# A change to a kernel

A Trainium2 kernel in raw Bass for eight cores. Each change is traced through the code before it is run; then its result is given, and at the end why.

## The inputs

From the reference program:

~~~python
D_MODEL = 1024
BATCH = 8
SEQ = 2048
DEPTH = 4
N_META = 16
MIX_W = D_MODEL
ATT_W = MIX_W // 2
REC_W = MIX_W - ATT_W
ATT_HEAD_DIM = 64
N_ATT_HEADS = ATT_W // ATT_HEAD_DIM
N_REC_BLOCKS = 8
REC_BLOCK = REC_W // N_REC_BLOCKS
CONV_WIDTH = 4
RG_C = 8.0
D_FF = 4 * D_MODEL
Q_BLOCK = 128
NORM_EPS = 1e-6
D_IN = 3 * ATT_W + N_ATT_HEADS + 2 * REC_W
def setup_inputs(seed: int = 0) -> dict:
    key = jax.random.key(seed)
    ks = jax.random.split(key, 24)
    f32 = jnp.float32
    L = DEPTH
    nrm = lambda k, shape, s: (jax.random.normal(k, shape, f32) * s)
    x = jax.random.normal(ks[0], (BATCH, SEQ, D_MODEL), f32)
    meta = nrm(ks[1], (N_META, D_MODEL), 1.0)
    attn_norm_g = 1.0 + nrm(ks[2], (L, D_MODEL), 0.02)
    w_in = nrm(ks[3], (L, D_MODEL, D_IN), D_MODEL ** -0.5)
    b_f = jax.random.uniform(ks[4], (L, N_ATT_HEADS), f32, 1.0, 5.0)
    conv_w = nrm(ks[5], (L, CONV_WIDTH, REC_W), CONV_WIDTH ** -0.5)
    conv_b = nrm(ks[6], (L, REC_W), 0.02)
    w_gate_a = nrm(ks[7], (L, N_REC_BLOCKS, REC_BLOCK, REC_BLOCK), REC_BLOCK ** -0.5)
    b_gate_a = nrm(ks[8], (L, REC_W), 0.02)
    w_gate_x = nrm(ks[9], (L, N_REC_BLOCKS, REC_BLOCK, REC_BLOCK), REC_BLOCK ** -0.5)
    b_gate_x = nrm(ks[10], (L, REC_W), 0.02)
    u = jax.random.uniform(ks[11], (L, REC_W), f32, 0.9, 0.999)
    a_base = u ** (1.0 / RG_C)
    lru_L = jnp.log(a_base) - jnp.log1p(-a_base)
    attn_out_g = 1.0 + nrm(ks[12], (L, ATT_W), 0.02)
    rec_out_g = 1.0 + nrm(ks[13], (L, REC_W), 0.02)
    w_out = nrm(ks[14], (L, MIX_W, D_MODEL), (MIX_W * 2 * DEPTH) ** -0.5)
    mlp_norm_g = 1.0 + nrm(ks[15], (L, D_MODEL), 0.02)
    w_up = nrm(ks[16], (L, D_MODEL, D_FF), D_MODEL ** -0.5)
    w_down = nrm(ks[17], (L, D_FF, D_MODEL), (D_FF * 2 * DEPTH) ** -0.5)
    final_g = 1.0 + nrm(ks[18], (D_MODEL,), 0.02)
    return {"x": x, "meta": meta, "attn_norm_g": attn_norm_g, "w_in": w_in,
            "b_f": b_f, "conv_w": conv_w, "conv_b": conv_b,
            "w_gate_a": w_gate_a, "b_gate_a": b_gate_a,
            "w_gate_x": w_gate_x, "b_gate_x": b_gate_x, "lru_L": lru_L,
            "attn_out_g": attn_out_g, "rec_out_g": rec_out_g, "w_out": w_out,
            "mlp_norm_g": mlp_norm_g, "w_up": w_up, "w_down": w_down,
            "final_g": final_g}
~~~

## The kernel

This version passes the check below. Parts that the changes do not touch are left out, as marked.

~~~python
import numpy as np
import concourse.bass as bass
import concourse.mybir as mybir
from concourse.bass_utils import run_bass_kernel_spmd
F32 = mybir.dt.float32
BF16 = mybir.dt.bfloat16
AF = mybir.ActivationFunctionType
ALU = mybir.AluOpType
DEPTH = 4
T = 2064
S = 2048
D = 1024
# ... lines 13 to 17 left out
TT = [(0, 512), (512, 512), (1024, 512), (1536, 384), (1920, 144)]
BACK = (4, 3, 2, 1, 0)
KT = [(128 * i, 128) for i in range(16)] + [(2048, 16)]
# ... lines 21 to 23 left out
class Count:
    def __init__(self, nc, name, keys, step=1):
        self.sem = nc.alloc_semaphore(name)
        self.step = step
        self.at = {}
# ... lines 29 to 33 left out
    def up(self, key):
        self.done += self.step
        assert self.at[key] == self.done, (key, self.at[key], self.done)
        return self.sem, self.step
# ... lines 38 to 44 left out
    def wait_ge(self, sem, val):
        if self.had.get(sem.name, 0) < val:
            self.had[sem.name] = val
            self.e.wait_ge(sem, val)
# ... lines 49 to 126 left out
def att_order():
    slots, fill, first = [], {}, {}
    for J in BACK:
        first[J] = len(slots)
        keys = [i for i, (k0, _) in enumerate(KT) if k0 < sum(TT[J])]
        if J == 4:
            keys = [tuple(keys[i:i + 2]) for i in range(0, len(keys), 2)]
        else:
            keys = [(i,) for i in keys]
# ... lines 136 to 163 stand in the diff
    if k0 < t0:
        return 0, 0
    return k0 - t0, nk
UNITS = []
# ... lines 168 to 174 left out
UIDX = {k: i for i, k in enumerate(UNITS)}
# ... lines 176 to 178 left out
for _j, (_l, _name, _g, _u) in enumerate(UNITS):
# ... lines 180 to 192 left out
def build():
    nc = bass.Bass("TRN2", target_bir_lowering=False)
    nl = DEPTH
# ... lines 196 to 203 left out
    hsp = nc.dram_tensor("hsp", [5, 128, 4096], F32, kind="Internal").ap()
# ... lines 205 to 209 left out
    HQ = sb("HQ", [128, 8 * T], F32)
    H = [HQ[:, 8 * t0:8 * (t0 + n)].rearrange("p (c t) -> p c t", t=n) for t0, n in TT]
    Q = [HQ[:, 8 * t0:8 * t0 + 4 * n].bitcast(BF16).rearrange("p (h t) -> p h t", t=n) for t0, n in TT]
    K = [HQ[:, 8 * t0 + 4 * n:8 * t0 + 8 * n].bitcast(BF16).rearrange("p (h t) -> p h t", t=n) for t0, n in TT]
    ZT = sb("ZT", [128, 8, T], BF16)
    HID = sb("HID", [128, 8, T], BF16)
    HIDf = HID.rearrange("p c t -> p (c t)")
# ... lines 217 to 235 left out
    PSA = nc.alloc_psum_tensor("ps", [128, 8, 512], F32).ap()
    PS = [PSA[:, i] for i in range(8)]
    off = [0]
    def take(shape, dtype):
        n = int(np.prod(shape[1:]))
        nb = (n * (4 if dtype == F32 else 2) + 31) // 32 * 32
        assert off[0] + nb <= arena_bytes, (off[0], nb, arena_bytes)
        a = ARENA[:, off[0] // 4:(off[0] + nb) // 4]
        off[0] += nb
        if dtype != F32:
            a = a.bitcast(dtype)
        a = a[:, 0:n]
        return a.rearrange("p (a b) -> p a b", b=shape[2]) if len(shape) == 3 else a
    STL = [take([128, 1024], F32) for _ in range(2)]
    off[0] = 0
    RX = take([128, 4, 515], F32)
    RC = take([128, 4, 512], F32)
    RCB = take([128, 4, 512], BF16)
    RSQ = take([128, 4, 512], BF16)
    RRS = take([128, 512], F32)
# ... lines 256 to 262 stand in the diff
    RL = [take([128, 512], F32) for _ in range(4)]
    FSQ = [take([128, 512], BF16) for _ in range(3)]
    FRS = take([128, 512], F32)
    MRf = MR.rearrange("p c t -> p (c t)").bitcast(F32)
    STO = [MRf[:, 1024 * i:1024 * i + 1024] for i in range(2)]
    FY = [MRf[:, 2048 + 1024 * i:3072 + 1024 * i].rearrange("p (c t) -> p c t", t=128) for i in range(2)]
# ... lines 269 to 275 stand in the diff
    FP = [FPa[:, k] for k in range(3)]
    V = HIDf[:, 0:17 * 768].rearrange("p (i c) -> p i c", c=768)
    Vh = HIDf[:, 0:17 * 768].rearrange("p (i a b d) -> p i a b d", a=4, b=3, d=64)
    C = lambda name, keys, step=1: Count(nc, name, keys, step)
    layers = range(nl)
# ... lines 281 to 284 left out
    HSP = [C("s_hsp%d" % j, layers, 16) for j in range(5)]
    HRE = [C("s_hre%d" % j, layers, 16) for j in range(5)]
    FQK = C("s_fqk", layers, 16 * 10)
    FON = C("s_fones", [0], 16 * 8)
    FSP = C("s_fsp", layers, 16 * 2)
    GL = [C("s_gate%d" % i, [l for l in layers if l % 2 == i], 16 * 17) for i in range(2)]
# ... lines 291 to 300 left out
    NIDX = {k: i for i, k in enumerate(norms)}
    NA = C("s_nrm_act", [(m, kc) for m in norms for kc in (range(10) if m[1] == 0 else (8, 9))])
# ... lines 303 to 315 left out
    KVD = C("s_v_dve", [(l, i) for l in layers for i in range(17) if i % 2 == 1])
    KFP = C("s_f_pe", [(l, ti) for l in layers for ti in range(5)])
    KFA = C("s_f_act", [(l, ti) for l in layers for ti in range(6)])
    KFD = C("s_f_dve", [(l, k) for l in layers for k in ("c", "p0", "d0", "p1", "d1", "p2")])
# ... lines 320 to 336 stand in the diff
    KUD = C("s_up_dve", [(l,) + k for l in layers for k in ups])
    UPS = list(UPI)
    dns = [(l, g) + k for l in layers for g in range(4) for k in down_order(l, g)]
    DNI = {k: i for i, k in enumerate(dns)}
# ... lines 341 to 349 left out
        t0, n = TT[ti]
        return [(t0 // 128 + b, t0 + 128 * b, min(128, n - 128 * b)) for b in range((n + 127) // 128)]
    def last_of(unit):
# ... lines 353 to 361 left out
        if name == "up":
            return KUP[l, g, u, 1, 0]
        return KDP[l, g, u, 1, 0 if g < 3 else 4]
    def weights(eng, l, name, g, u):
        j = UIDX[l, name, g, u]
        eng.wait_ge(*WL[WSLOT[j]][j])
        return WB[WSLOT[j]]
    def hready(eng, l, which, kc, t0, n):
# ... lines 370 to 375 left out
        elif which == 1:
            eng.wait_ge(*KPD[l, win_of(t0), kc])
        else:
            eng.wait_ge(*KDD[l - 1, 3, kc // 2, kc % 2, win_of(t0)])
# ... lines 380 to 386 stand in the diff
    def blocks_upto(ti):
        return blocks_of(ti)[-1][0]
    def pool():
        e = Once(nc.gpsimd)
# ... lines 391 to 395 left out
        for a, sg, how in ((neg_bf, -1, ALU.is_gt), (id_f, 1, ALU.is_equal), (id_bf, 1, ALU.is_equal)):
            e.wait_ge(*CONST[10])
            nc.gpsimd.affine_select(out=a, in_=a, pattern=[[sg, 128]], compare_op=how, fill=0.0,
# ... lines 399 to 418 left out
        def load_gates(l):
# ... lines 420 to 423 left out
            sem = GL[i].up(l)[0]
            for q in range(2):
                for dst, srcw in ((GA[i], w_ga), (GX[i], w_gx)):
                    for nn in range(4):
                        nc.gpsimd.dma_start(out=dst[64 * q:64 * q + 64, nn, 64 * q:64 * q + 64],
                                            in_=srcw[l, 2 * nn + q]).then_inc(sem, 16)
            nc.gpsimd.dma_start(out=WF[i], in_=w_in[l, :, 1536:1544].rearrange("(kc p) c -> p kc c", p=128)).then_inc(sem, 16)
        load_gates(0)
        load_units(NWB)
        for l in layers:
# ... lines 434 to 437 left out
            if l + 1 < nl:
# ... lines 439 to 444 left out
            if l + 1 < nl:
                load_units(UIDX[l + 1, "xr", 0, 0] + NWB)
    def sp():
        e = Once(nc.sync)
        def load_params(l):
            i = l % 2
# ... lines 451 to 457 stand in the diff
            for j, (t0, n) in enumerate(TT):
                if l == 0:
                    e.wait_ge(*LA_[blocks_upto(j)])
# ... lines 461 to 463 left out
                nc.sync.dma_start(out=hsp[j, :, 0:8 * n], in_=HQ[:, 8 * t0:8 * (t0 + n)]).then_inc(*HSP[j].up(l))
        def gate_rows(l):
            sem = FQK.up(l)[0]
# ... lines 467 to 472 left out
            nc.sync.dma_start(out=fk[3:6].rearrange("k h t -> h k t"), in_=FPa).then_inc(FSP.sem, 16)
            e.wait_ge(*FSP[l])
            for j, (t0, n) in enumerate(TT):
                e.wait_ge(*HSP[j][l])
# ... lines 477 to 488 stand in the diff
                e.wait_ge(*LT[i - 2, 1])
            nc.sync.dma_start(out=STL[i % 2][0:n, :], in_=hin[t0:t0 + n, :]).then_inc(*HIN[i % 2].up(i))
        e.wait_ge(*CONST.all)
        sem = FON.up(0)[0]
        for dst, src in ((fq[3:6], ones_bf), (fk[0:3], mones_bf)):
            rows = dst.rearrange("k h t -> (k h t)").rearrange("(r c) -> r c", c=128)
            for r0, nr in ((0, 128), (128, 128), (256, 128), (384, 3)):
                nc.sync.dma_start(out=rows[r0:r0 + nr], in_=src[0:nr, :]).then_inc(sem, 16)
# ... lines 497 to 503 stand in the diff
        for b, (t0, n) in enumerate(KT):
            e.wait_ge(*KS0[b])
            e.wait_ge(*KS1[b])
# ... lines 507 to 512 left out
    def pe():
        e = Once(nc.tensor)
        mm_ = nc.tensor.matmul
        e.wait_ge(*CONST.all)
        def norm(m):
            l, which, j = m
            n = TT[j][1]
            ps = PS[norm_bank(m)]
            if which == 0 and l > 0 and j < 2:
                e.wait_ge(*KUA[UPS[160 * l - 1]])
            elif which == 0 and j >= 2:
                e.wait_ge(*NA[(l, which, j - 2), 8])
            for kc in range(8):
                if which == 0:
                    e.wait_ge(*NA[m, kc])
# ... lines 528 to 531 left out
        def zready(l, which, t0, n):
            e.wait_ge(*ND[(l, which, win_of(t0 + n - 1)), 7])
        for i, (t0, n) in enumerate(KT):
# ... lines 535 to 548 left out
        for l in layers:
            par = l % 2
            def xy(step, n, c):
# ... lines 552 to 555 left out
                if k < 2 and l == 0:
                    e.wait_ge(*NA[(0, 0, 4 - k), 8])
# ... lines 558 to 567 left out
            def gate(n, c):
# ... lines 569 to 581 left out
                else:
                    e.wait_ge(*KUA[UPS[160 * l - 1]])
# ... lines 584 to 594 left out
            def fill(it):
# ... lines 596 to 610 left out
                else:
                    _, w_, u, mm, ti = it
# ... lines 613 to 616 left out
                    x.then_inc(*KQP.up((l, w_, u, mm, ti)))
# ... lines 618 to 667 left out
            def scores(t):
                _, J, p, keys = ITEMS[t]
                ps2 = PSA[:, 2 * (t % 2):2 * (t % 2) + 2]
                n = TT[J][1]
                for z, i in enumerate(keys):
                    k0, nk = KT[i]
                    q0, nd = att_cols(J, i)
                    w = win_of(k0)
                    k0 -= TT[w][0]
                    for ab in range(2):
                        h = 2 * p + ab
                        ps = ps2[0:nk, z, ab * n:ab * n + n] if J == 4 else ps2[0:nk, ab, 0:n]
                        x = mm_(ps[:, q0:n], lhsT=K[w][0:70, h, k0:k0 + nk], rhs=Q[J][0:70, h, q0:n], start=True, stop=(nd == 0))
                        if nd > 0:
                            x = mm_(ps[:, q0:q0 + nd], lhsT=id_bf[:, 0:nk], rhs=neg_bf[:, 0:nd], start=False, stop=True)
                x.then_inc(*KSP.up((l, t)))
            def attnorm(t):
                J = ITEMS[t][1]
                n = TT[J][1]
                e.wait_ge(*KOD[l, GRP.index((J, 3)), 1])
                for c in range(4):
                    x = mm_(PS[2 * (t % 2)][:, 0:n], lhsT=ones_bf, rhs=ASQ[:, c, 0:n], start=(c == 0), stop=(c == 3))
                x.then_inc(*KSP.up((l, t)))
            def values(t):
                _, J, p, keys = ITEMS[t]
# ... lines 693 to 726 stand in the diff
                elif t >= 2 and ITEMS[t - 2][0] == "n":
                    e.wait_ge(*KNA[l, ITEMS[t - 2][1]])
                if ITEMS[t][0] == "s":
                    scores(t)
                elif ITEMS[t][0] == "n":
                    attnorm(t)
                if t >= 2 and ITEMS[t - 2][0] == "s":
# ... lines 734 to 759 stand in the diff
                    w = weights(e, l, "dn", g, u)
                    e.wait_ge(*KUD[l, g, 3, 1, ti])
                    if k - 160 * l < 4:
                        e.wait_ge(*NA[(l, 1, 0), 8])
                    else:
                        e.wait_ge(*KDD[dns[k - 4]])
                    for kc in range(8):
# ... lines 767 to 773 stand in the diff
    def pe_finish(e, ti):
        t0, n = TT[ti]
        for kc in range(8):
# ... lines 777 to 779 left out
            elif kc == 0:
                e.wait_ge(*KUA[UPS[-1]])
            nc.tensor.matmul(PS[3][:, 0:n], lhsT=ones_bf, rhs=FSQ[(8 * ti + kc) % 3][:, 0:n], start=(kc == 0), stop=(kc == 7)).then_inc(
                *KSS.up((ti, kc)))
        for b, tb, nb in blocks_of(ti):
            for g in range(2):
                q = 2 * b + g
                p3 = PS[q % 3].rearrange("p (a b) -> p a b", b=128)
# ... lines 788 to 796 left out
    def act():
        e = Once(nc.scalar)
        act_ = nc.scalar.activation
        e.wait_ge(*CONST.all)
        def norm(m):
            l, which, j = m
            t0, n = TT[j]
            for kc in range(8):
# ... lines 805 to 807 left out
                act_(out=NSQ[:, kc, 0:n], in_=H[j][:, kc, :], func=AF.Square).then_inc(*NA.up((m, kc)))
            normexp(m)
        def normexp(m):
            l, which, j = m
            n = TT[j][1]
            e.wait_ge(*NP[m])
            if NIDX[m] > 0:
                e.wait_ge(*ND[norms[NIDX[m] - 1], 7])
            act_(out=NRS[:, 0:n], in_=PS[norm_bank(m)][:, 0:n], func=AF.Ln, bias=EPSB, scale=1.0 / D).then_inc(*NA.up((m, 8)))
            e.wait_ge(*NA[m, 8])
            act_(out=NRS[:, 0:n], in_=NRS[:, 0:n], func=AF.Exp, scale=-0.5).then_inc(*NA.up((m, 9)))
        for i, (t0, n) in enumerate(KT):
# ... lines 820 to 822 left out
            act_(out=H[w][:, 0:4, t0 - TT[w][0]:t0 - TT[w][0] + n], in_=ps3[:, :, 0:n], func=AF.Copy).then_inc(*LA_.up(i))
# ... lines 824 to 826 left out
        for l in layers:
            par = l % 2
            PP = PPt[par]
# ... lines 830 to 832 left out
            act_(out=SM[:, 16:20], in_=PP[:, 28:32], func=AF.Exp, scale=-1.0).then_inc(*KRA.up((l, "sp1")))
            e.wait_ge(*KRA[l, "sp1"])
            act_(out=SM[:, 16:20], in_=SM[:, 16:20], func=AF.Ln, bias=1.0).then_inc(*KRA.up((l, "sp2")))
            def xcopy(n, c):
# ... lines 837 to 842 left out
                else:
                    e.wait_ge(*KUD[UPS[160 * l - 1]])
                act_(out=RX[:, c, 3:3 + N], in_=PS[4 + XY.index(("xr", n, c)) % 2][:, 0:N], func=AF.Copy).then_inc(*KRA.up((l, "x", n, c)))
            def evict(it):
                t0, n = TT[it[-1]]
                ps = PS[6 + FILLS.index(it) % 2]
                if it[0] == "f":
                    e.wait_ge(*KFP[l, it[1]])
                    e.wait_ge(*KRD[l, "sm2", -1])
                    for j in range(2):
                        e.wait_ge(*HSP[j][l])
# ... lines 854 to 858 left out
                else:
                    _, w_, u, mm, ti = it
# ... lines 861 to 864 left out
                    act_(out=dst[0:64, 4 * u + 2 * mm, :], in_=ps[0:64, 0:n], func=AF.Copy).then_inc(*KQA.up((l, w_, u, mm, ti)))
                    act_(out=dst[0:64, 4 * u + 2 * mm + 1, :], in_=ps[64:128, 0:n], func=AF.Copy).then_inc(*KQB.up((l, w_, u, mm, ti)))
            def sqr(n):
# ... lines 868 to 871 left out
                act_(out=RSQ[:, :, 0:N], in_=RG[:, :, 0:N], func=AF.Square).then_inc(*KRA.up((l, "sqr", n)))
            def recnorm(n):
# ... lines 874 to 877 left out
                act_(out=RRS[:, 0:N], in_=PS[0][:, 0:N], func=AF.Ln, bias=EPSB, scale=1.0 / 512).then_inc(*KRA.up((l, "n1", n)))
                e.wait_ge(*KRA[l, "n1", n])
                act_(out=RRS[:, 0:N], in_=RRS[:, 0:N], func=AF.Exp, scale=-0.5).then_inc(*KRA.up((l, "n2", n)))
            def gelu(n, c):
# ... lines 882 to 886 left out
                act_(out=RG[:, c, 0:N], in_=PS[4 + XY.index(("yr", n, c)) % 2][:, 0:N], func=AF.Gelu_apprx_tanh).then_inc(*KRA.up((l, "gelu", n, c)))
# ... lines 888 to 893 left out
            for n in range(5):
                N = TT[n][1]
                for c in range(4):
# ... lines 897 to 903 left out
                    act_(out=RA[:, c, 0:N], in_=PS[b][:, 0:N], func=AF.Tanh, bias=SM[:, 8 + c:9 + c], scale=0.5).then_inc(*KRA.up((l, "r", n, c)))
                    act_(out=RI[:, c, 0:N], in_=PS[b + 1][:, 0:N], func=AF.Tanh, bias=SM[:, 12 + c:13 + c], scale=0.5).then_inc(
                        *KRA.up((l, "i", n, c)))
                for c in range(4):
                    e.wait_ge(*KRA[l, "r", n, c])
                    act_(out=RA[:, c, 0:N], in_=RA[:, c, 0:N], func=AF.Exp, bias=SM[:, c:c + 1], scale=SM[:, c:c + 1]).then_inc(
# ... lines 910 to 914 left out
                act_(out=RM[:, :, 0:N], in_=RA[:, :, 0:N], func=AF.Square).then_inc(*KRA.up((l, "aa", n)))
                evict(FILL[n + 1][1])
                e.wait_ge(*KRA[l, "aa", n])
                act_(out=RM[:, :, 0:N], in_=RM[:, :, 0:N], func=AF.Ln, bias=QRT, scale=-0.25).then_inc(*KRA.up((l, "ln", n)))
                evict(FILL[n + 1][2])
                e.wait_ge(*KRA[l, "ln", n])
                act_(out=RM[:, :, 0:N], in_=RM[:, :, 0:N], func=AF.Exp, scale=0.5).then_inc(*KRA.up((l, "mult", n)))
                if n >= 1:
                    sqr(n - 1)
                for it in FILL[n + 1][3:5]:
                    evict(it)
                if n >= 1:
                    recnorm(n - 1)
                for it in FILL[n + 1][5:]:
                    evict(it)
# ... lines 930 to 935 left out
            for i, (t0, nk) in enumerate(KT):
                if i % 2 == 0:
                    if i == 4:
                        recnorm(4)
                    if i == 16:
                        e.wait_ge(*KRD[l, "mr", 4, 3])
# ... lines 942 to 947 stand in the diff
                n = TT[J][1]
                ps2 = PSA[:, 2 * (t % 2):2 * (t % 2) + 2]
                if kind == "s":
                    nk = KT[keys[0]][1]
                    q0, nd = att_cols(J, keys[-1])
                    e.wait_ge(*KSP[l, t])
                    if t >= 4 and ITEMS[t - 4][0] == "s":
                        e.wait_ge(*KOP[l, t - 4])
                    elif t >= 5:
                        e.wait_ge(*KOP[l, t - 5])
                    if J < 4:
                        src, dst = ps2[0:nk, :, q0:n], PT[t % 4][0:nk, :, q0:n]
                    elif len(keys) == 2:
                        src, dst = ps2[0:nk, :, 0:2 * n], PT[t % 4][0:nk, :, 0:2 * n]
                    else:
                        src = ps2[0:nk, 0, 0:2 * n].rearrange("p (a q) -> p a q", a=2)[:, :, q0:n]
                        dst = PT[t % 4][0:nk, 0, 0:2 * n].rearrange("p (a q) -> p a q", a=2)[:, :, q0:n]
                    act_(out=dst, in_=src, func=AF.Exp, scale=0.125).then_inc(*KEA.up((l, t)))
# ... lines 966 to 995 stand in the diff
                    continue
                for kc in range(8):
                    k = 8 * ti + kc
# ... lines 999 to 1001 left out
                    act_(out=FSQ[k % 3][:, 0:n], in_=H[ti][:, kc, :], func=AF.Square).then_inc(*KSA.up((ti, kc)))
# ... lines 1003 to 1005 left out
                act_(out=FRS[:, 0:n], in_=PS[3][:, 0:n], func=AF.Ln, bias=EPSB, scale=1.0 / D).then_inc(*KSA.up((ti, 8)))
                e.wait_ge(*KSA[ti, 8])
                act_(out=FRS[:, 0:n], in_=FRS[:, 0:n], func=AF.Exp, scale=-0.5).then_inc(*KSA.up((ti, 9)))
                for b, tb, nb in blocks_of(ti):
                    e.wait_ge(*KST[b, 0])
                    if b >= 2:
                        e.wait_ge(*OUT[b % 2][b - 2])
                    act_(out=STO[b % 2][0:nb, 0:512], in_=PS[(2 * b) % 3][0:nb, :], func=AF.Copy).then_inc(*KS0.up(b))
    def dve():
# ... lines 1015 to 1027 stand in the diff
        for i, (t0, n) in enumerate(KT):
            ps3 = PS[(2 * i + 1) % 4].rearrange("p (a b) -> p a b", b=128)
            e.wait_ge(*LT[i, 1])
            w = win_of(t0)
            v.tensor_copy(out=H[w][:, 4:8, t0 - TT[w][0]:t0 - TT[w][0] + n], in_=ps3[:, :, 0:n]).then_inc(*LD_.up(i))
            for j in range(5):
                if i == blocks_upto(j):
                    normmul((0, 0, j))
        for l in layers:
            par = l % 2
            PP = PPt[par]
            e.wait_ge(*KRA[l, "sp2"])
            v.tensor_scalar(out=SM[:, 0:4], in0=SM[:, 16:20], scalar1=-4.0, scalar2=None, op0=ALU.mult).then_inc(*KRD.up((l, "sm0", -1)))
            v.tensor_scalar(out=SM[:, 8:16], in0=PP[:, 20:28], scalar1=0.5, scalar2=None, op0=ALU.mult).then_inc(*KRD.up((l, "sm1", -1)))
            if l > 0:
                e.wait_ge(*KFA[l - 1, 4])
            v.tensor_scalar(out=SM[0:8, 20:21], in0=PP[0:8, 64:65], scalar1=-1.0, scalar2=None, op0=ALU.mult).then_inc(*KRD.up((l, "sm2", -1)))
            v.memset(RX[:, :, 0:3], 0.0).then_inc(*KRD.up((l, "halo", -1)))
            def conv(n, c):
# ... lines 1047 to 1051 left out
                v.tensor_scalar(out=RC[:, c, 0:N], in0=RX[:, c, 3:3 + N], scalar1=PP[:, c * 4 + 3:c * 4 + 4],
                                scalar2=PP[:, 16 + c:17 + c], op0=ALU.mult, op1=ALU.add).then_inc(*KRD.up((l, "c0", n, c)))
                for kk in (2, 1, 0):
                    e.wait_ge(*KRD[l, "c%d" % (2 - kk), n, c])
                    v.scalar_tensor_tensor(out=RC[:, c, 0:N], in0=RX[:, c, kk:kk + N], scalar=PP[:, c * 4 + kk:c * 4 + kk + 1],
                                           in1=RC[:, c, 0:N], op0=ALU.mult, op1=ALU.add).then_inc(*KRD.up((l, "c%d" % (3 - kk), n, c)))
# ... lines 1058 to 1065 left out
            def recout(n):
                t0, N = TT[n]
                e.wait_ge(*KRA[l, "n2", n])
                for c in range(4):
                    v.scalar_tensor_tensor(out=MR[:, c, t0:t0 + N], in0=RG[:, c, 0:N], scalar=PP[:, 32 + c:33 + c],
                                           in1=RRS[:, 0:N], op0=ALU.mult, op1=ALU.mult).then_inc(*KRD.up((l, "mr", n, c)))
# ... lines 1072 to 1074 left out
            for n in range(6):
                for c in range(4):
                    if n >= 1:
                        N = TT[n - 1][1]
                        e.wait_ge(*KRA[l, "gelu", n - 1, c])
                        v.tensor_tensor(out=RG[:, c, 0:N], in0=RG[:, c, 0:N], in1=RM[:, c, 0:N], op=ALU.mult).then_inc(*KRD.up((l, "rec", n - 1, c)))
                    if n < 5:
                        N = TT[n][1]
                        e.wait_ge(*KRA[l, "i", n, c])
                        v.scalar_tensor_tensor(out=RI[:, c, 0:N], in0=RI[:, c, 0:N], scalar=1.0, in1=RC[:, c, 0:N],
                                               op0=ALU.add, op1=ALU.mult).then_inc(*KRD.up((l, "u1", n, c)))
# ... lines 1086 to 1089 left out
                if n < 5:
                    N = TT[n][1]
                    for c in range(4):
                        e.wait_ge(*KRA[l, "mult", n])
                        e.wait_ge(*KRD[l, "u1", n, c])
                        v.tensor_tensor(out=RI[:, c, 0:N], in0=RI[:, c, 0:N], in1=RM[:, c, 0:N], op=ALU.mult).then_inc(*KRD.up((l, "u2", n, c)))
# ... lines 1096 to 1098 left out
                        v.tensor_tensor_scan(out=RM[:, c, 0:N], data0=RA[:, c, 0:N], data1=RI[:, c, 0:N],
                                             initial=0.0 if n == 0 else HL[:, c:c + 1], op0=ALU.mult, op1=ALU.add).then_inc(
# ... lines 1101 to 1103 left out
                if n == 4:
                    e.wait_ge(*KFA[l, 5])
                    v.tensor_tensor_scan(out=FC, data0=FL, data1=FL, initial=0.0, op0=ALU.add, op1=ALU.max).then_inc(*KFD.up((l, "c")))
                    e.wait_ge(*KFD[l, "c"])
                    v.tensor_scalar(out=FP[0], in0=FC, scalar1=8.0, scalar2=None, op0=ALU.mult).then_inc(*KFD.up((l, "p0")))
                    e.wait_ge(*KFD[l, "p0"])
                    v.scalar_tensor_tensor(out=FL, in0=FC, scalar=8.0, in1=FP[0], op0=ALU.mult, op1=ALU.subtract).then_inc(*KFD.up((l, "d0")))
# ... lines 1111 to 1115 left out
                    v.tensor_copy(out=FP[2], in_=FC).then_inc(*KFD.up((l, "p2")))
                if 1 <= n < 5:
                    recout(n - 1)
            def outadd(J, m):
# ... lines 1120 to 1126 stand in the diff
                v.tensor_tensor(out=NSQ[:, m, 0:n], in0=H[J][:, m, :], in1=H[J][:, m, :], op=ALU.mult).then_inc(*NQ.up(((l, 1, J), m)))
            for i, (t0, nk) in enumerate(KT):
                if i == 5:
                    recout(4)
                if i % 2 == 1:
# ... lines 1132 to 1186 stand in the diff
                    e.wait_ge(*KDP[l, g, u, mm, ti])
                    if g > 0:
# ... lines 1189 to 1198 stand in the diff
                                e.wait_ge(*KST[b - 2, 1])
                            for kc in range(8):
                                x = v.scalar_tensor_tensor(out=FY[b % 2][:, kc, 0:nb], in0=H[ti][:, kc, tb - t0:tb - t0 + nb],
                                                           scalar=PP[:, 52 + kc:53 + kc], in1=FRS[:, tb - t0:tb - t0 + nb],
                                                           op0=ALU.mult, op1=ALU.mult)
# ... lines 1204 to 1207 left out
                            v.tensor_copy(out=STO[b % 2][0:nb, 512:1024], in_=PS[(2 * b + 1) % 3][0:nb, :]).then_inc(*KS1.up(b))
# ... lines 1209 to 1227 left out
    for kc in range(8):
# ... lines 1229 to 1250 left out
~~~

## The check

Each version is built for the chip and then run in the instruction-level simulator with its race detector on. The run must end, and the outputs must be finite and agree with the reference within bounds. A version can fail by a data race, a semaphore race, a deadlock, NaN or inf, wrong values, a read of memory that it has not written, or a refusal by the build. The simulator fills memory that was never written with NaN and refuses most reads of bytes that still belong to an earlier tile.

## Change 1, to the kernel above

~~~diff
--- before.py
+++ after.py
@@ -136,28 +136,32 @@
         for p in range(4):
             slots += [("s", J, p, k) for k in keys]
         if J < 4:
-            slots.insert(first[J] + 8, ("n", J + 1, 0, ()))
+            slots.insert(first[J] + 10, ("n", J + 1, 0, ()))
     end = len(slots)
-    slots += [("gap", 0, 0, ())] * 5 + [("n", 0, 0, ())] + [("gap", 0, 0, ())] * 16
-    for J, a, d, z in ((4, first[3] + 12, 5, first[3] + 56), (3, first[2] + 12, 4, first[2] + 46), (2, first[1] + 11, 2, first[1] + 31)):
+    for J, a, d, z in ((4, first[3] + 14, 5, first[3] + 55), (3, first[2] + 14, 4, first[2] + 46), (2, first[1] + 14, 2, first[1] + 31)):
         for m in range(8):
             fill[a + d * m] = ("out", J, m)
         fill[z] = ("n2", J)
-    at = [first[0] + 12, first[0] + 14, end, end + 1, end + 2, end + 3, end + 6, end + 7]
-    for m in range(8):
-        fill[at[m]] = ("out", 1, m)
-    at = [end + 8, end + 10, end + 11, end + 12, end + 13, end + 14, end + 15, end + 16]
-    for m in range(8):
-        fill[at[m]] = ("out", 0, m)
-    fill[end + 9] = ("n2", 1)
+    up = [("up",) + k for k in UPS0]
+    tail = [("out", 1, m) for m in range(8)] + up[0:3] + [("n2", 1)] + up[3:6] + [("out", 0, m) for m in range(8)]
+    tail += up[6:10] + [("n2", 0)] + up[10:16]
+    for i, it in enumerate(tail):
+        fill[end + i] = it
+        slots.append(("n", 0, 0, ()) if i == 6 else ("gap", 0, 0, ()))
+    slots.append(("gap", 0, 0, ()))
     return slots, fill
+UPS0 = [(0, 0, mm, ti) for mm in range(2) for ti in (4, 3, 2)] + [(0, 0, mm, 1) for mm in range(2)]
+UPS0 += [(0, 1, mm, ti) for mm in range(2) for ti in (4, 3, 2, 1)]
 ITEMS, OFILL = att_order()
-OFILLS = [OFILL[t] for t in sorted(OFILL)] + [("n2", 0)]
+OFILLS = [OFILL[t] for t in sorted(OFILL) if OFILL[t][0] != "up"]
+OBANK = [7 if it[1] > 1 else (7, 5)[k % 2] for k, it in enumerate(OFILLS)]
+OPREV = [max([i for i in range(k) if OBANK[i] == OBANK[k]], default=None) for k in range(len(OFILLS))]
 NIT = len(ITEMS)
 LASTK = [max(i for i in range(17) if KT[i][0] < a + n) for a, n in TT]
 GRP = [(J, p) for J in BACK for p in range(4)]
 GEND = {t: GRP.index(it[1:3]) for t, it in enumerate(ITEMS) if it[0] == "s" and it[3][-1] == LASTK[it[1]]}
-SLAST = {J: max(t for t, it in enumerate(ITEMS) if it[0] == "s" and it[1] == J) for J in BACK}
+SLAST = {max(t for t, it in enumerate(ITEMS) if it[0] == "s" and it[1] == J): J for J in BACK}
+ABANK = [((4, 5), (6, 4), (5, 6))[g % 3] for g in range(20)]
 def att_cols(J, i):
     k0, nk = KT[i]
     t0, n = TT[J]
@@ -256,7 +260,7 @@
     off[0] = 0
     PT = [take([128, 2, 512], BF16) for _ in range(4)]
     OT = take([128, 5, 512], F32)
-    ARS = take([128, 512], F32)
+    ASQ = take([128, 4, 512], BF16)
     off[0] = arena_bytes - 8192
     NSQ = take([128, 8, 512], BF16)
     off[0] = 0
@@ -269,7 +273,8 @@
     RG4 = [HIDf[:, 8 * T - 4096 * (4 - i):8 * T - 4096 * (3 - i)].bitcast(F32).rearrange("p (c t) -> p c t", t=512) for i in range(4)]
     RA, RI, RM, RG = RG4
     LN = [HIDf[:, 17 * 768 + 1024 * i:17 * 768 + 1024 * i + 1024].bitcast(F32) for i in range(2)]
-    ASQ = ZT[:, 4:8, 0:512]
+    ARS = HIDf[:, 17 * 768 + 2048:17 * 768 + 3072].bitcast(F32)
+    RAW = [[ZT[:, 4 + 2 * i + ab, 0:1024].bitcast(F32) for ab in range(2)] for i in range(2)]
     FL = HQ[96:104, 0:T]
     FC = HQ[96:104, T:2 * T]
     FPa = HQ[96:104, 2 * T:2 * T + 3 * T // 2].bitcast(BF16).rearrange("p (k t) -> p k t", t=T)
@@ -320,17 +325,19 @@
     KSP = C("s_att_s", [(l, t) for l in layers for t in range(NIT) if ITEMS[t][0] != "gap"])
     KEA = C("s_att_exp", [(l, t) for l in layers for t in range(NIT) if ITEMS[t][0] == "s"])
     KOP = C("s_att_o", [(l, t) for l in layers for t in range(NIT) if ITEMS[t][0] == "s"])
-    KEV = C("s_att_ev", [(l, g, k) for l in layers for g in range(20) for k in range(4)])
+    KOA = C("s_att_oa", [(l, g) for l in layers for g in range(20)])
+    KEV = C("s_att_ev", [(l, g, k) for l in layers for g in range(20) for k in range(2)])
+    KLS = C("s_att_sum", [(l, g) for l in layers for g in range(20)], 32)
     KLA = C("s_att_ln", [(l, g, s) for l in layers for g in range(20) for s in range(2)])
     KOD = C("s_att_od", [(l, g, s) for l in layers for g in range(20) for s in range(2)])
     KNA = C("s_att_nln", [(l, J) for l in layers for J in BACK])
     KNB = C("s_att_nexp", [(l, J) for l in layers for J in BACK])
-    KND = C("s_att_nd", [(l, J) for l in layers for J in BACK])
+    KND = C("s_att_nd", [(l, J, c) for l in layers for J in BACK for c in (1, 3)])
     om = [(ti, m) for ti in BACK for m in range(8)]
     KPP = C("s_out_pe", [(l,) + k for l in layers for k in om])
     KPD = C("s_out_dve", [(l,) + k for l in layers for k in om])
     ups = [(g, u, mm, ti) for g in range(4) for u in range(4) for mm in range(2) for ti in BACK]
-    ups[0:10] = [(0, 0, mm, ti) for mm in range(2) for ti in (4, 3, 2, 1)] + [(0, 0, mm, 0) for mm in range(2)]
+    ups[0:40] = UPS0 + [(0, u, mm, 0) for u in range(2) for mm in range(2)] + [k for k in ups if k[0] == 0 and k[1] >= 2]
     UPI = {(l,) + k: i + 160 * l for l in layers for i, k in enumerate(ups)}
     KUP = C("s_up_pe", [(l,) + k for l in layers for k in ups])
     KUA = C("s_up_act", [(l,) + k for l in layers for k in ups])
@@ -380,7 +387,7 @@
     def norm_bank(m):
         l, which, j = m
         if which == 1:
-            return 6 + OFILLS.index(("n2", j)) % 2
+            return OBANK[OFILLS.index(("n2", j))]
         if which == 0 and l > 0:
             return j % 2
         return 4 + j % 2
@@ -451,7 +458,7 @@
             if l >= 2:
                 e.wait_ge(*KRD[l - 2, "mr", 4, 3])
                 e.wait_ge(*KFA[l - 2, 4])
-                e.wait_ge(*KND[l - 2, 0])
+                e.wait_ge(*KND[l - 2, 0, 3])
                 e.wait_ge(*ND[(l - 2, 1, 0), 7])
             nc.sync.dma_start(out=PPt[i], in_=ppd[l]).then_inc(*PPL[i].up(l))
         def spill(l):
@@ -477,12 +484,16 @@
                 e.wait_ge(*ND[(l, 0, j), 7])
                 nc.sync.dma_start(out=Q[j][64:70], in_=fq[:, :, t0:t0 + n]).then_inc(sem, 16)
                 nc.sync.dma_start(out=K[j][64:70], in_=fk[:, :, t0:t0 + n]).then_inc(sem, 16)
-        def reload(l):
-            for j in BACK:
-                t0, n = TT[j]
-                e.wait_ge(*HSP[j][l])
-                e.wait_ge(*KSP[l, SLAST[j]])
-                nc.sync.dma_start(out=HQ[:, 8 * t0:8 * (t0 + n)], in_=hsp[j, :, 0:8 * n]).then_inc(*HRE[j].up(l))
+        def shift(l, g):
+            n = TT[GRP[g][0]][1]
+            sem = KLS.up((l, g))[0]
+            e.wait_ge(*KEV[l, g, 1])
+            if g >= 2:
+                e.wait_ge(*KOD[l, g - 2, 0])
+            elif l > 0:
+                e.wait_ge(*KOD[l - 1, 18 + g, 0])
+            nc.sync.dma_start(out=LN[g % 2][0:64, 0:n], in_=RAW[g % 2][0][64:128, 0:n]).then_inc(sem, 16)
+            nc.sync.dma_start(out=LN[g % 2][64:128, 0:n], in_=RAW[g % 2][1][0:64, 0:n]).then_inc(sem, 16)
         load_params(0)
         for i, (t0, n) in enumerate(KT):
             if i >= 2:
@@ -497,7 +508,8 @@
         for l in layers:
             spill(l)
             gate_rows(l)
-            reload(l)
+            for g in range(20):
+                shift(l, g)
             if l + 1 < nl:
                 e.wait_ge(*KPD[l, 0, 7])
                 load_params(l + 1)
@@ -693,34 +705,53 @@
                 n = TT[J][1]
                 g = GRP.index((J, p))
                 e.wait_ge(*KEA[l, t])
-                if keys[0] == 0 and g >= 1:
-                    e.wait_ge(*KEV[l, g - 1, 3])
                 for z, i in enumerate(keys):
                     nk = KT[i][1]
                     q0, _ = att_cols(J, i)
                     for ab in range(2):
+                        if i == 0 and g >= 2 - ab:
+                            e.wait_ge(*KEV[l, g - 2 + ab, 1 - ab])
                         pt = PT[t % 4][0:nk, z, ab * n:ab * n + n] if J == 4 else PT[t % 4][0:nk, ab, 0:n]
-                        x = mm_(PS[4 + ab][:, q0:n], lhsT=V[0:nk, i, 192 * p + 64 * ab:192 * p + 64 * ab + 128],
+                        x = mm_(PS[ABANK[g][ab]][:, q0:n], lhsT=V[0:nk, i, 192 * p + 64 * ab:192 * p + 64 * ab + 128],
                                 rhs=pt[:, q0:n], start=(i == 0), stop=(i == LASTK[J]))
+                        if ab == 0 and i == LASTK[J]:
+                            x.then_inc(*KOA.up((l, g)))
                 x.then_inc(*KOP.up((l, t)))
+            def obank(q):
+                p = OPREV[q]
+                if p is None and OBANK[q] == 5:
+                    e.wait_ge(*KEV[l, 18, 1])
+                elif p is not None and OFILLS[p][0] == "out":
+                    e.wait_ge(*KPD[(l,) + OFILLS[p][1:]])
+                elif p is not None:
+                    e.wait_ge(*NA[(l, 1, OFILLS[p][1]), 8])
             def outproj(J, m):
                 t0, n = TT[J]
                 q = OFILLS.index(("out", J, m))
                 w = weights(e, l, "o", 0, m // 2)
-                e.wait_ge(*KND[l, J])
-                if q >= 2 and OFILLS[q - 2][0] == "out":
-                    e.wait_ge(*KPD[(l,) + OFILLS[q - 2][1:]])
-                elif q >= 2:
-                    e.wait_ge(*NA[(l, 1, OFILLS[q - 2][1]), 8])
+                e.wait_ge(*KND[l, J, 3])
+                obank(q)
                 for kc in range(8):
                     rhs = ZT[:, kc, t0:t0 + n] if kc < 4 else MR[:, kc - 4, t0:t0 + n]
-                    x = mm_(PS[6 + q % 2][:, 0:n], lhsT=w[:, kc, (m % 2) * 128:(m % 2) * 128 + 128], rhs=rhs,
+                    x = mm_(PS[OBANK[q]][:, 0:n], lhsT=w[:, kc, (m % 2) * 128:(m % 2) * 128 + 128], rhs=rhs,
                             start=(kc == 0), stop=(kc == 7))
                 x.then_inc(*KPP.up((l, J, m)))
             def n2(J):
-                q = OFILLS.index(("n2", J))
-                e.wait_ge(*KPD[(l,) + OFILLS[q - 2][1:]])
+                obank(OFILLS.index(("n2", J)))
                 norm((l, 1, J))
+            def up(g, u, mm, ti):
+                t0, n = TT[ti]
+                k = UPI[l, g, u, mm, ti]
+                w = weights(e, l, "up", g, u)
+                zready(l, 1, t0, n)
+                if k - 160 * l < 4:
+                    e.wait_ge(*KNA[l, 0])
+                else:
+                    e.wait_ge(*KUA[UPS[k - 4]])
+                for kc in range(8):
+                    x = mm_(PS[k % 4][:, 0:n], lhsT=w[:, kc, mm * 128:mm * 128 + 128], rhs=ZT[:, kc, t0:t0 + n],
+                            start=(kc == 0), stop=(kc == 7))
+                x.then_inc(*KUP.up((l, g, u, mm, ti)))
             for t in range(NIT):
                 if t >= 2 and ITEMS[t - 2][0] == "s":
                     e.wait_ge(*KEA[l, t - 2])
@@ -734,26 +765,14 @@
                     values(t - 2)
                 if t in OFILL and OFILL[t][0] == "out":
                     outproj(*OFILL[t][1:])
+                elif t in OFILL and OFILL[t][0] == "n2":
+                    n2(OFILL[t][1])
                 elif t in OFILL:
-                    n2(OFILL[t][1])
+                    up(*OFILL[t][1:])
             for g in range(4):
-                for (g_, u, mm, ti) in ups:
-                    if g_ != g:
-                        continue
-                    t0, n = TT[ti]
-                    k = UPI[l, g, u, mm, ti]
-                    w = weights(e, l, "up", g, u)
-                    zready(l, 1, t0, n)
-                    if k - 160 * l == 2:
-                        n2(0)
-                    if k - 160 * l < 4:
-                        e.wait_ge(*KNA[l, 0])
-                    else:
-                        e.wait_ge(*KUA[UPS[k - 4]])
-                    for kc in range(8):
-                        x = mm_(PS[k % 4][:, 0:n], lhsT=w[:, kc, mm * 128:mm * 128 + 128], rhs=ZT[:, kc, t0:t0 + n],
-                                start=(kc == 0), stop=(kc == 7))
-                    x.then_inc(*KUP.up((l, g, u, mm, ti)))
+                for k in ups:
+                    if k[0] == g and k not in UPS0:
+                        up(*k)
                 for (u, mm, ti) in down_order(l, g):
                     t0, n = TT[ti]
                     k = DNI[l, g, u, mm, ti]
@@ -767,7 +786,7 @@
                         x = mm_(PS[4 + k % 4][:, 0:n], lhsT=w[:, kc, mm * 128:mm * 128 + 128], rhs=HID[:, kc, t0:t0 + n],
                                 start=(kc == 0), stop=(kc == 7))
                     x.then_inc(*KDP.up((l, g, u, mm, ti)))
-                    if l + 1 < nl and g == 3 and ti > 0 and (u, mm) == (1, 1):
+                    if l + 1 < nl and g == 3 and ti > 0 and (u, mm) == ((0, 1) if ti < 4 else (1, 1)):
                         norm((l + 1, 0, ti - 1))
                     if l + 1 == nl and g == 3 and (u, mm) == (3, 1):
                         pe_finish(e, ti)
@@ -942,6 +961,15 @@
                     e.wait_ge(*KVP[l, i])
                     act_(out=Vh[0:nk, i, :, 0:3:2, :], in_=PS[4 + i % 4][0:nk, :].rearrange("p (a b d) -> p a b d", a=4, b=2),
                          func=AF.Copy).then_inc(*KVA.up((l, i)))
+            def relu(g, u, mm, ti):
+                n = TT[ti][1]
+                k = UPI[l, g, u, mm, ti]
+                e.wait_ge(*KUP[l, g, u, mm, ti])
+                if k - 160 * l < 4:
+                    e.wait_ge(*KOP[l, max(GEND)])
+                if k >= 4:
+                    e.wait_ge(*KUD[UPS[k - 4]])
+                act_(out=RL[k % 4][:, 0:n], in_=PS[k % 4][:, 0:n], func=AF.Relu).then_inc(*KUA.up((l, g, u, mm, ti)))
             e.wait_ge(*KRD[l, "mr", 4, 3])
             for t in range(NIT):
                 kind, J, p, keys = ITEMS[t]
@@ -966,30 +994,28 @@
                 elif kind == "n":
                     e.wait_ge(*KSP[l, t])
                     if J < 4:
-                        e.wait_ge(*KND[l, J + 1])
+                        e.wait_ge(*KND[l, J + 1, 3])
                     act_(out=ARS[:, 0:n], in_=ps2[:, 0, 0:n], func=AF.Ln, bias=EPSB, scale=1.0 / 512).then_inc(*KNA.up((l, J)))
                     e.wait_ge(*KNA[l, J])
                     act_(out=ARS[:, 0:n], in_=ARS[:, 0:n], func=AF.Exp, scale=-0.5).then_inc(*KNB.up((l, J)))
-                if t - 4 in GEND:
-                    g = GEND[t - 4]
+                if t in SLAST:
+                    e.wait_ge(*HSP[J][l])
+                    nc.scalar.dma_start(out=HQ[:, 8 * TT[J][0]:8 * sum(TT[J])], in_=hsp[J, :, 0:8 * n]).then_inc(*HRE[J].up(l))
+                if t - 1 in OFILL and OFILL[t - 1][0] == "up":
+                    relu(*OFILL[t - 1][1:])
+                if t - 6 in GEND:
+                    g = GEND[t - 6]
                     n = TT[GRP[g][0]][1]
                     ln = LN[g % 2][:, 0:n]
-                    e.wait_ge(*KEV[l, g, 3])
+                    e.wait_ge(*KLS[l, g])
                     act_(out=ln, in_=ln, func=AF.Ln).then_inc(*KLA.up((l, g, 0)))
                     e.wait_ge(*KLA[l, g, 0])
                     act_(out=ln, in_=ln, func=AF.Exp, scale=-1.0).then_inc(*KLA.up((l, g, 1)))
                 if t - 1 in OFILL and OFILL[t - 1][0] == "n2":
                     normexp((l, 1, OFILL[t - 1][1]))
-            e.wait_ge(*KND[l, 0])
-            for (g, u, mm, ti) in ups:
-                n = TT[ti][1]
-                k = UPI[l, g, u, mm, ti]
-                if k - 160 * l == 2:
-                    normexp((l, 1, 0))
-                e.wait_ge(*KUP[l, g, u, mm, ti])
-                if k >= 4:
-                    e.wait_ge(*KUD[UPS[k - 4]])
-                act_(out=RL[k % 4][:, 0:n], in_=PS[k % 4][:, 0:n], func=AF.Relu).then_inc(*KUA.up((l, g, u, mm, ti)))
+            for k in ups:
+                if k not in UPS0:
+                    relu(*k)
             for ti, (t0, n) in enumerate(TT):
                 if l + 1 < nl:
                     norm((l + 1, 0, ti))
@@ -1015,13 +1041,13 @@
         e = Once(nc.vector)
         v = nc.vector
         e.wait_ge(*CONST.all)
-        def normmul(m):
+        def normmul(m, kcs=range(8)):
             l, which, j = m
             t0, n = TT[j]
             gcol = 36 if which == 0 else 44
             e.wait_ge(*PPL[l % 2][l])
             e.wait_ge(*NA[m, 9])
-            for kc in range(8):
+            for kc in kcs:
                 hready(e, l, which, kc, t0, n)
                 v.scalar_tensor_tensor(out=ZT[:, kc, t0:t0 + n], in0=H[j][:, kc, :], scalar=PPt[l % 2][:, gcol + kc:gcol + kc + 1],
                                        in1=NRS[:, 0:n], op0=ALU.mult, op1=ALU.mult).then_inc(*ND.up((m, kc)))
@@ -1120,7 +1146,7 @@
                 n = TT[J][1]
                 e.wait_ge(*HRE[J][l])
                 e.wait_ge(*KPP[l, J, m])
-                v.tensor_tensor(out=H[J][:, m, :], in0=PS[6 + OFILLS.index(("out", J, m)) % 2][:, 0:n], in1=H[J][:, m, :], op=ALU.add).then_inc(
+                v.tensor_tensor(out=H[J][:, m, :], in0=PS[OBANK[OFILLS.index(("out", J, m))]][:, 0:n], in1=H[J][:, m, :], op=ALU.add).then_inc(
                     *KPD.up((l, J, m)))
                 e.wait_ge(*KPD[l, J, m])
                 e.wait_ge(*NP[norms[NIDX[l, 1, J] - 1]])
@@ -1132,55 +1158,57 @@
                     e.wait_ge(*KVP[l, i])
                     v.tensor_copy(out=Vh[0:nk, i, :, 0:3:2, :], in_=PS[4 + i % 4][0:nk, :].rearrange("p (a b d) -> p a b d", a=4, b=2)).then_inc(
                         *KVD.up((l, i)))
-            for t in range(NIT):
-                if ITEMS[t][0] == "n":
-                    J = ITEMS[t][1]
-                    t0, n = TT[J]
-                    e.wait_ge(*KNB[l, J])
-                    for c in range(4):
-                        x = v.scalar_tensor_tensor(out=ZT[:, c, t0:t0 + n], in0=OT[:, GRP.index((J, c)) % 5, 0:n], scalar=PP[:, 60 + c:61 + c],
-                                                   in1=ARS[:, 0:n], op0=ALU.mult, op1=ALU.mult)
-                    x.then_inc(*KND.up((l, J)))
+            def attmul(J, cs):
+                t0, n = TT[J]
+                e.wait_ge(*KNB[l, J])
+                for c in cs:
+                    x = v.scalar_tensor_tensor(out=ZT[:, c, t0:t0 + n], in0=OT[:, GRP.index((J, c)) % 5, 0:n], scalar=PP[:, 60 + c:61 + c],
+                                               in1=ARS[:, 0:n], op0=ALU.mult, op1=ALU.mult)
+                x.then_inc(*KND.up((l, J, cs[-1])))
+            def relu2(g, u, mm, ti):
+                t0, n = TT[ti]
+                r = RL[UPI[l, g, u, mm, ti] % 4][:, 0:n]
+                e.wait_ge(*KUA[l, g, u, mm, ti])
+                v.tensor_tensor(out=HID[:, 2 * u + mm, t0:t0 + n], in0=r, in1=r, op=ALU.mult).then_inc(*KUD.up((l, g, u, mm, ti)))
+            for t in range(NIT + 1):
                 if t - 2 in GEND:
                     g = GEND[t - 2]
+                    n = TT[GRP[g][0]][1]
+                    e.wait_ge(*KOA[l, g])
+                    if g >= 2:
+                        e.wait_ge(*KOD[l, g - 2, 0])
+                    v.tensor_copy(out=RAW[g % 2][0][:, 0:n], in_=PS[ABANK[g][0]][:, 0:n]).then_inc(*KEV.up((l, g, 0)))
+                    e.wait_ge(*KOP[l, t - 2])
+                    v.tensor_copy(out=RAW[g % 2][1][:, 0:n], in_=PS[ABANK[g][1]][:, 0:n]).then_inc(*KEV.up((l, g, 1)))
+                if t - 1 in OFILL and OFILL[t - 1][0] == "out":
+                    outadd(*OFILL[t - 1][1:])
+                elif t - 1 in OFILL and OFILL[t - 1][0] == "up":
+                    relu2(*OFILL[t - 1][1:])
+                for d in (2, 3):
+                    if 0 <= t - d < NIT and ITEMS[t - d][0] == "n":
+                        attmul(ITEMS[t - d][1], (2 * d - 4, 2 * d - 3))
+                if t - 8 in GEND:
+                    g = GEND[t - 8]
                     J, p = GRP[g]
                     n = TT[J][1]
-                    ln, ot = LN[g % 2], OT[:, g % 5]
-                    e.wait_ge(*KOP[l, t - 2])
+                    raw, ln, ot = RAW[g % 2], LN[g % 2], OT[:, g % 5]
+                    e.wait_ge(*KEV[l, g, 1])
+                    e.wait_ge(*KLA[l, g, 1])
                     if g >= 5:
-                        e.wait_ge(*KND[l, GRP[g - 5][0]])
-                    if g >= 2:
-                        e.wait_ge(*KOD[l, g - 2, 0])
-                    v.tensor_copy(out=ln[0:64, 0:n], in_=PS[4][64:128, 0:n]).then_inc(*KEV.up((l, g, 0)))
-                    v.tensor_copy(out=ln[64:128, 0:n], in_=PS[5][0:64, 0:n]).then_inc(*KEV.up((l, g, 1)))
-                    v.tensor_copy(out=ot[0:64, 0:n], in_=PS[4][0:64, 0:n]).then_inc(*KEV.up((l, g, 2)))
-                    v.tensor_copy(out=ot[64:128, 0:n], in_=PS[5][64:128, 0:n]).then_inc(*KEV.up((l, g, 3)))
-                if t - 5 in GEND:
-                    g = GEND[t - 5]
-                    J, p = GRP[g]
-                    n = TT[J][1]
-                    ln, ot = LN[g % 2], OT[:, g % 5]
-                    e.wait_ge(*KLA[l, g, 1])
-                    v.tensor_tensor(out=ot[:, 0:n], in0=ot[:, 0:n], in1=ln[:, 0:n], op=ALU.mult).then_inc(*KOD.up((l, g, 0)))
+                        e.wait_ge(*KND[l, GRP[g - 5][0], 3])
+                    v.tensor_tensor(out=ot[0:64, 0:n], in0=raw[0][0:64, 0:n], in1=ln[0:64, 0:n], op=ALU.mult)
+                    v.tensor_tensor(out=ot[64:128, 0:n], in0=raw[1][64:128, 0:n], in1=ln[64:128, 0:n], op=ALU.mult).then_inc(*KOD.up((l, g, 0)))
                     e.wait_ge(*KOD[l, g, 0])
                     if J < 4:
                         e.wait_ge(*KSP[l, ITEMS.index(("n", J + 1, 0, ()))])
                     v.tensor_tensor(out=ASQ[:, p, 0:n], in0=ot[:, 0:n], in1=ot[:, 0:n], op=ALU.mult).then_inc(*KOD.up((l, g, 1)))
-                if t - 1 in OFILL and OFILL[t - 1][0] == "out":
-                    outadd(*OFILL[t - 1][1:])
-                if t - 3 in OFILL and OFILL[t - 3][0] == "n2":
-                    normmul((l, 1, OFILL[t - 3][1]))
+                for d in (3, 4, 5, 6):
+                    if t - d in OFILL and OFILL[t - d][0] == "n2":
+                        normmul((l, 1, OFILL[t - d][1]), (2 * d - 6, 2 * d - 5))
             for g in range(4):
-                for (g_, u, mm, ti) in ups:
-                    if g_ != g:
-                        continue
-                    t0, n = TT[ti]
-                    r = RL[UPI[l, g, u, mm, ti] % 4]
-                    if UPI[l, g, u, mm, ti] - 160 * l == 2:
-                        normmul((l, 1, 0))
-                    e.wait_ge(*KUA[l, g, u, mm, ti])
-                    v.tensor_tensor(out=HID[:, 2 * u + mm, t0:t0 + n], in0=r[:, 0:n], in1=r[:, 0:n], op=ALU.mult).then_inc(
-                        *KUD.up((l, g, u, mm, ti)))
+                for k in ups:
+                    if k[0] == g and k not in UPS0:
+                        relu2(*k)
                 for (u, mm, ti) in down_order(l, g):
                     t0, n = TT[ti]
                     m = 2 * u + mm
@@ -1189,10 +1217,12 @@
                         e.wait_ge(*KDD[l, g - 1, u, mm, ti])
                     v.tensor_tensor(out=H[ti][:, m, :], in0=PS[4 + DNI[l, g, u, mm, ti] % 4][:, 0:n], in1=H[ti][:, m, :],
                                     op=ALU.add).then_inc(*KDD.up((l, g, u, mm, ti)))
-                    if g == 3 and m == 7:
-                        if l + 1 < nl:
-                            normmul((l + 1, 0, ti))
-                            continue
+                    if g == 3 and l + 1 < nl and 1 <= ti <= 3 and 3 <= m <= 6:
+                        normmul((l + 1, 0, ti - 1), (2 * m - 6, 2 * m - 5))
+                    if g == 3 and l + 1 < nl and ti == 4 and m == 7:
+                        normmul((l + 1, 0, 3))
+                        normmul((l + 1, 0, 4))
+                    if g == 3 and l + 1 == nl and m == 7:
                         for b, tb, nb in blocks_of(ti):
                             e.wait_ge(*KSA[ti, 9])
                             if b >= 2:
~~~

### Trace

1. The diff in order.
- `att_order`: moves the "n" slots to `first[J] + 10`, moves the "out"/"n2" fills, and builds a 34-entry tail that holds out(1), out(0), n2(1), n2(0) and 16 "up" units, with `("n", 0, 0, ())` at tail index 6.
- Tables: `OBANK` (banks 7, 5), `OPREV`, `ABANK` (banks 4, 5, 6), and `SLAST` now keyed by t.
- Memory: `ASQ` moves to the arena, `ARS` to HID, and a new `RAW` sits in ZT chunks 4 to 7, columns 0 to 1023.
- Semaphores: new `KOA` and `KLS`, `KEV` with two keys per group, `KND` with two keys per J, and a new order of `ups`.
- SP: `reload` goes and `shift` comes. ACT issues the reload DMA and has `relu`; its ln/exp of sums moves to `t - 6`.
- PE: `values`, `obank`, `outproj`, `n2`, `up`.
- DVE: `normmul` in pieces, `attmul`, `relu2`, eviction to `RAW`, and the group multiply at `t - 8` instead of `t - 5`. The last down pass is interleaved with the next norm.

2. Slot numbers. J=4 has 17 keys in 9 pairs, times 4 p: 36 slots, 0 to 35. J=3 has 15 keys: 60 + 1 = 61, so first[3] = 36 and first[2] = 97. J=2 has 12 keys: 49, so first[1] = 146. J=1 has 8 keys: 33, so first[0] = 179. J=0 has 4 keys: 17, so end = 196. In J=0 the "n" of J=1 stands at 189; p=2 holds 187, 188, 190, 191 and p=3 holds 192 to 195. `GEND` therefore has 191 → 18 and 195 → 19. The tail gives 196 to 203 = out(1, 0..7), 204 to 206 up, 207 n2(1), 208 to 210 up, 211 to 218 out(0), 219 to 222 up, 223 n2(0), 224 to 229 up. Item 202 is the "n" of J=0. NIT is 231.

3. Accumulator banks. `ABANK` walks 4,5 / 6,4 / 5,6, a ring of three. For ab=0 of group g the earlier owner is ab=1 of g-2, and the wait is `KEV[l, g - 2, 1]`. For ab=1 it is ab=0 of g-1, and the wait is `KEV[l, g - 1, 0]`. Both match, for g=2 (banks 5, 6) and for g=19 (banks 6, 4). Bank 5 as an output bank starts after group 18, whose eviction is awaited in `obank`. Bank 7 is outside the ring. Closed.

4. `up` order. `UPS0` has 6 + 2 + 8 = 16 entries, the same sequence as in the tail. `ups[0:40]` is 16 + 4 + 20 = 40, so the ordering assert in `Count.up` holds. `relu` for k < 4 writes `RL` over `PT`, and waits `KOP[l, max(GEND)]`, the last values pass. Closed.

5. `RAW` and the row shift. DVE writes RAW[g%2] after `KOD[l, g - 2, 0]`; SP's DMA reads it after `KEV[l, g, 1]` and raises `KLS` by 2 × 16 = 32, its step; ACT waits for the full count. The DMA of g-2 has finished reading, because KOD[g-2,0] follows KLA, which follows KLS. Columns 0 to 1023 of chunks 4 to 7 are next written by `normmul((l, 1, 1))` at DVE t = 210 onward, after the last group's multiply on the same engine in the intended order. Operands of both multiplies start on equal partitions. Closed.

6. First "n". At PE t=46, `attnorm` for J=4 waits `KOD[l, 3, 1]`. GEND of g=3 is 35, so DVE makes it at t=43. Before that DVE needs nothing from PE past t=42. The "n" of J=1 at 189: g=15 ends at 178 and DVE makes its KOD at 186, earlier than 189. Ordered.

7. Last "n", item 202. Is KOD of group 19 reachable? PE at t=202 runs `attnorm(t)`, whose first line is `e.wait_ge(*KOD[l, GRP.index((J, 3)), 1])` with g=19. Only after it, in the same iteration, comes `outproj(*OFILL[t][1:])`, and OFILL[202] is ("out", 1, 6).
DVE's producer is the block `if t - 8 in GEND`; 195 + 8 = 203. In iteration t=203 the lines stand in this order: eviction at `t - 2` (201 is not in GEND), then `if t - 1 in OFILL and OFILL[t - 1][0] == "out": outadd(...)`, which is outadd(1, 6), then `attmul`, and then the `t - 8` block.
`outadd` starts with waits on `HRE[1]` and `KPP[l, 1, 6]`. KPP(1, 6) is raised only by the last matmul of outproj(1, 6), which stands behind the wait of `attnorm` in PE's instruction stream.

8. Can anything break this ring? PE waits for KOD(19,1); DVE raises it only after the add that needs KPP(1,6); PE raises that only past its wait. KOD's counts run in key order and `up` asserts them, so no other increment meets the last value of the layer. `Once` drops a wait only when PE has already waited for that value; earlier PE waits on KOD in layer 0 are for groups 3, 7, 11 and 15. The PE's reorder window moves LDWEIGHTS ahead of matmuls by the Trainium skill's tensor engine page; it keeps MATMULs in program order, and does not let a matmul pass a blocked semaphore wait at the head of the stream. The removed code had the "n" at end + 5 and the multiply at `t - 5`, that is end + 4, ahead of its consumer; the new distances are 7 slots against 8. Finding: a cycle between PE and DVE in layer 0, on every schedule.

9. Are the engines sure to get that far? ACT at t=201 does ln/exp of group 19 (`t - 6`) after KLS, which SP raises after DVE's eviction at t=197: no cycle. Reload of J=1 is issued by ACT at its last score item, 178, so HRE[1] is met. ACT at t=202 waits `KSP[l, 202]`, which is the same jam and adds nothing that frees it. out(1, 0) to out(1, 5) run normally.

10. Remaining places. The arena's new end is 8192 + 10240 + 4096 = 22528 bytes against 20480 before, and `NSQ` sits at `arena_bytes - 8192`; the size of the arena is left out, so overlap there cannot be decided. HIDf holds ARS at elements 15104 to 16128 of 16512: inside. ACT's reload DMA follows the `KSP` wait of the last score item of J, and it overwrites only Q[J] and K[J], not needed by smaller J. The ordering of `normmul` pieces in the last down pass depends on `down_order`, left out.

11. Weighing. The cycle at items 202/203 follows from constants and line order alone, in the first layer, whatever the timing. A race through NSQ and ASQ would come earlier, but rests on an unseen size. The forecast is that the run stops with PE at `KOD[0, 19, 1]` and DVE at `KPP[0, 1, 6]`, each waiting for the other.

Verdict before the run: it deadlocks (chance of passing: 3 in 100).

### Result

The version failed with a semaphore race.

~~~text
SemaphoreRace: SP (I-640) increments semaphore 153:s_att_sum from 512 to 528 and is not ordered after Activation (I-25756)'s wait for it >= 512, which can be met by SP (I-636) (incremented it to 496), SP (I-637) (incremented it to 512) and also by SP (I-637) (incremented it to 512) and this update: on hardware the wait may pass after either.
~~~

## Trying a fix

The message's 512 is 16 × 32: ACT's wait is `KLS[0, 15]`. I-636 and I-637 are group 15's copies, and I-640, going to 528, is group 16's first. `shift(0, 16)` waits only for `KEV[0, 16, 1]` and `KOD[0, 14, 0]`. DVE makes that eviction at t=184, but group 15's multiply, which follows ACT's wait, only at 186. Thus I-640 follows neither the wait nor both counted copies, and ACT may read unfinished `LN`. Earlier groups are long enough; groups 17 to 19 have the same slip. SP must wait for `KLS[l, g - 1]`, which needs no second semaphore. Steps 7 and 8 hold too: the PE/DVE ring at 202/203 lies behind this stop. Moving the last "n" to 203 lets outproj(1, 6) precede it.

~~~diff
--- before.py
+++ after.py
@@ -148,5 +148,5 @@
     for i, it in enumerate(tail):
         fill[end + i] = it
-        slots.append(("n", 0, 0, ()) if i == 6 else ("gap", 0, 0, ()))
+        slots.append(("n", 0, 0, ()) if i == 7 else ("gap", 0, 0, ()))
     slots.append(("gap", 0, 0, ()))
     return slots, fill
@@ -493,4 +493,6 @@
             elif l > 0:
                 e.wait_ge(*KOD[l - 1, 18 + g, 0])
+            if g >= 1:
+                e.wait_ge(*KLS[l, g - 1])
             nc.sync.dma_start(out=LN[g % 2][0:64, 0:n], in_=RAW[g % 2][0][64:128, 0:n]).then_inc(sem, 16)
             nc.sync.dma_start(out=LN[g % 2][64:128, 0:n], in_=RAW[g % 2][1][0:64, 0:n]).then_inc(sem, 16)
~~~

Each pair of copies now starts only after the previous full count, so no early increment can fill it. SP's wait needs only copies it has already issued, which adds no ring. With "n" at 203, DVE's add of out(1, 6) no longer waits behind it, and `KND[l, 0, 3]` still comes at DVE t=206, before out(0) at 211. The remaining risks are the unseen arena size, where `NSQ` may meet `ASQ`, and the number of weight slots. Chance of passing: 76 in 100.

The patched version passed the check.

The pass confirms that the two hunks together are accepted. It does not prove the `i == 7` hunk alone, and the patched version was not run on a chip. The added wait cures the shared count; it gives up having copies of neighbouring groups in flight together. "SP must wait for `KLS[l, g - 1]`" is too strong: a wait for `KLA[l, g - 1, 0]`, behind ACT's wait, would order it too.

## Why change 1 failed

Where DMAs raise a semaphore, an increment of theirs that a wait did not count is safe only behind that wait or behind the increments it counted. The message reports an update that has neither order. The Trainium skill's DMA page says that with two DMAs in flight on one semaphore a wait can pass before the earlier has landed. The second rule: a producer may not stand behind work that its consumer releases later.

The trace in hindsight. Step 5 went wrong. It wrote "raises `KLS` by 2 × 16 = 32, its step; ACT waits for the full count", and tested reuse only between g and g - 2. Nothing was checked about g + 1, which shares the semaphore but uses the other `LN`. Step 2 held first[0] = 179 and J=0's four keys, and step 6 held that group 15 ends at 178; setting `t - 2` for group 16 against `t - 8` for group 15 would have shown the missing order.

Step 5 is also loose on `RAW`: DVE reaches chunks 4 and 5 at t = 212, not 210, which changes nothing.

The cycle of steps 7 and 8 recounts correctly from the code, but no run shows it: the failing run stopped at an earlier place, and the patched version has `if i == 7`. Step 11 looked for something earlier than the cycle only in `NSQ` and `ASQ`, and so ranked the cycle first; its forecast of where the run stops was false.

To carry over. When a change gives a stream of DMAs one cumulative semaphore, check for each wait that the next DMA on that semaphore is issued only after the wait has passed, or after the DMAs that it counts have completed, at the tightest spacing of the schedule. Order on the buffers, here by `g - 2`, does not give order on a count shared with g + 1.
